# A change to a kernel

A Trainium2 kernel in Tile. Each change is traced through the code before it is run; then its result is given, and at the end why.

## The inputs

From the reference program:

~~~python
D_MODEL = 1024
BATCH = 1
SEQ = 1024
DEPTH = 1
D_SSM = 384
SSM_GROUP = 16
N_SSM_GROUPS = D_SSM // SSM_GROUP
SSM_STATE = 64
POOL_WINDOWS = (2, 4, 8, 16)
N_POOL_GROUPS = len(POOL_WINDOWS)
POOL_GROUP = 64
D_POOL = N_POOL_GROUPS * POOL_GROUP
MAX_WINDOW = max(POOL_WINDOWS)
SGU_HEADS = 6
SGU_HEAD_DIM = 64
D_SGU = SGU_HEADS * SGU_HEAD_DIM
CHUNK = 128
D_MIX = D_SSM + D_POOL + D_SGU
D_IN = D_SSM + D_POOL + 2 * D_SGU
D_FF = ((8 * D_MODEL // 3 + 255) // 256) * 256
EPS = 1e-6
kernel_name = "hybrid_s5_pool_sgu_trunk"
_first_inputs = setup_inputs
_narrow_inputs = setup_inputs
~~~

The reference program's inputs, by name, type and shape:

~~~text
x: float32 [1, 1024, 1024]
g_mix: float32 [1, 1024]
w_in: float32 [1, 1024, 1408]
A_re: float32 [1, 24, 64]
A_im: float32 [1, 24, 64]
log_dt: float32 [1, 24]
B_re: float32 [1, 24, 64, 16]
B_im: float32 [1, 24, 64, 16]
C_re: float32 [1, 24, 16, 64]
C_im: float32 [1, 24, 16, 64]
D_skip: float32 [1, 384]
w_glu: float32 [1, 384, 384]
b_glu: float32 [1, 384]
w_pool: float32 [1, 4, 64, 64]
pool_scale: float32 [1, 256]
sgu_ln_g: float32 [1, 384]
sgu_ln_b: float32 [1, 384]
w_spatial: float32 [1, 6, 128, 128]
b_spatial: float32 [1, 6, 128]
w_out: float32 [1, 1024, 1024]
g_ffn: float32 [1, 1024]
w_gate: float32 [1, 1024, 2816]
w_up: float32 [1, 1024, 2816]
w_down: float32 [1, 2816, 1024]
g_final: float32 [1024]
~~~

## The kernel

This version passes the check below. Lines that stand in the diff are not repeated here, as marked.

~~~python
import math
from contextlib import ExitStack
import numpy as np
import concourse.bass as bass
import concourse.tile as tile
from concourse import mybir
from concourse._compat import with_exitstack
F32 = mybir.dt.float32
F32R = mybir.dt.float32r
I32 = mybir.dt.int32
AF = mybir.ActivationFunctionType
ALU = mybir.AluOpType
PSUM = bass.MemoryType.PSUM
P = 128
D = 1024
NT = 1024
KD = D // P
DFF = 2816
NF = DFF // P
D_SSM = 384
G = 24
CH = 16
NS = 64
L = 8
EPS = 1e-6
WINDOWS = (2, 4, 8, 16)
@with_exitstack
def trunk(ctx: ExitStack, tc: tile.TileContext, A, O, dump=None):
    nc = tc.nc
    V, S, GP, PE, SY = nc.vector, nc.scalar, nc.gpsimd, nc.tensor, nc.sync
    mult, add, sub = ALU.mult, ALU.add, ALU.subtract
    def dbg(name, ap):
        if dump and name in O:
            SY.dma_start(O[name], ap)
# ... lines 35 to 53 stand in the diff
        vh = pool.tile(shape, F32, tag="rs_v", name="rs_v", bufs=2)
        V.tensor_single_scalar(bits, src.bitcast(I32), 1, ALU.logical_shift_right)
        V.tensor_scalar(bits, bits, -1, 0x5F3759DF, mult, add)
        eng.tensor_scalar(vh, src, -0.5, None, mult)
        y = bits.bitcast(F32)
        for it in range(3):
            eng.tensor_tensor(t, y, y, mult)
# ... lines 61 to 67 stand in the diff
    def exp_(dst, x, e):
        k, r, q, s1, s2 = sm("ek"), sm("er"), sm("eq"), sm("es1", I32), sm("es2", I32)
        e.tensor_scalar(x, x, -250.0, 100.0, ALU.max, ALU.min)
        e.tensor_scalar(k, x, 1.4426950408889634, 12582912.0, mult, add)
        e.tensor_scalar(k, k, 12582912.0, None, sub)
        e.scalar_tensor_tensor(r, k, -0.693359375, x, mult, add)
        e.scalar_tensor_tensor(r, k, 2.12194440e-4, r, mult, add)
        e.tensor_scalar(q, r, 1.9875691500e-4, None, mult)
        for c in (1.3981999507e-3, 8.3334519073e-3, 4.1665795894e-2, 1.6666665459e-1, 5.0000001201e-1, 1.0):
            e.scalar_tensor_tensor(q, q, c, r, add, mult)
        e.tensor_scalar(q, q, 1.0, None, add)
        e.tensor_scalar(r, k, -126.0, 127.0, ALU.max, ALU.min)
        e.tensor_tensor(k, k, r, sub)
        e.tensor_scalar(k, k, -126.0, 127.0, ALU.max, ALU.min)
        e.tensor_scalar(s1, r, 127.0, 8388608.0, add, mult)
        e.tensor_scalar(s2, k, 127.0, 8388608.0, add, mult)
        e.tensor_tensor(q, q, s1.bitcast(F32), mult)
        e.tensor_tensor(dst, q, s2.bitcast(F32), mult)
    def sincos(sn, cs, th, e):
        k, r, z, h, m, n, t, u = (sm(x) for x in ("sk", "sr", "sz", "sh", "smm", "snn", "st", "su"))
        RND = 12582912.0
        e.tensor_scalar(k, th, 2.0 / math.pi, RND, mult, add)
        e.tensor_scalar(k, k, RND, None, sub)
        e.scalar_tensor_tensor(r, k, -1.5703125, th, mult, add)
        e.scalar_tensor_tensor(r, k, -4.837512969970703125e-4, r, mult, add)
        e.scalar_tensor_tensor(r, k, -7.54978995489188216e-8, r, mult, add)
        e.tensor_tensor(z, r, r, mult)
        e.tensor_scalar(t, z, -1.9515295891e-4, 8.3321608736e-3, mult, add)
        e.tensor_tensor(t, t, z, mult)
        e.scalar_tensor_tensor(t, t, -1.6666654611e-1, z, add, mult)
        e.tensor_tensor(t, t, r, mult)
        e.tensor_tensor(r, t, r, add)
        e.tensor_scalar(u, z, 2.443315711809948e-5, -1.388731625493765e-3, mult, add)
        e.tensor_tensor(u, u, z, mult)
        e.scalar_tensor_tensor(u, u, 4.166664568298827e-2, z, add, mult)
        e.scalar_tensor_tensor(u, u, -0.5, z, add, mult)
        e.tensor_scalar(u, u, 1.0, None, add)
        e.tensor_scalar(h, k, 0.5, 0.25, mult, sub)
        e.tensor_scalar(h, h, RND, RND, add, sub)
        e.scalar_tensor_tensor(m, h, -2.0, k, mult, add)
        e.tensor_scalar(n, m, -1.0, 1.0, mult, add)
        e.tensor_scalar(t, h, 0.5, 0.25, mult, sub)
        e.tensor_scalar(t, t, RND, RND, add, sub)
        e.scalar_tensor_tensor(h, t, -2.0, h, mult, add)
        e.tensor_scalar(h, h, -2.0, 1.0, mult, add)
        e.tensor_tensor(n, n, h, mult)
        e.tensor_tensor(m, m, h, mult)
        e.tensor_tensor(sn, r, n, mult)
        e.tensor_tensor(t, u, m, mult)
        e.tensor_tensor(sn, sn, t, add)
        e.tensor_tensor(cs, u, n, mult)
        e.tensor_tensor(t, r, m, mult)
# ... lines 120 to 129 stand in the diff
        exp_(dt, ldt, e)
        e.tensor_tensor(th, a_im, dt, mult)
        e.tensor_tensor(mag, a_re, dt, mult)
        exp_(mag, mag, e)
        sincos(sn, cs, th, e)
        e.memset(pw_r[:, 0], 1.0)
        e.memset(pw_i[:, 0], 0.0)
        ar, ai = pw_r[:, 1], pw_i[:, 1]
        e.tensor_tensor(ar, mag, cs, mult)
        e.tensor_tensor(ai, mag, sn, mult)
        e.tensor_tensor(den, a_re, a_re, mult)
        e.tensor_tensor(t, a_im, a_im, mult)
        e.tensor_tensor(den, den, t, add)
        V.reciprocal(den, den)
        e.scalar_tensor_tensor(t, ar, -1.0, a_re, add, mult)
        e.tensor_tensor(u, ai, a_im, mult)
        e.tensor_tensor(t, t, u, add)
        e.tensor_tensor(f_re, t, den, mult)
        e.tensor_tensor(u, ai, a_re, mult)
        e.scalar_tensor_tensor(t, ar, -1.0, a_im, add, mult)
        e.tensor_tensor(u, u, t, sub)
        e.tensor_tensor(u, u, den, mult)
        e.tensor_scalar(f_ims, u, sgn, None, mult)
        t4, u4 = (const.tile([P, 4, G], F32, tag="pt_" + x, name="pt_" + x) for x in "tu")
        for m in (1, 2, 4):
            br = pw_r[:, m:m + 1, :].to_broadcast([P, m, G])
            bi = pw_i[:, m:m + 1, :].to_broadcast([P, m, G])
            sr, si = pw_r[:, 1:m + 1], pw_i[:, 1:m + 1]
            e.tensor_tensor(t4[:, :m], sr, br, mult)
            e.tensor_tensor(u4[:, :m], si, bi, mult)
            e.tensor_tensor(pw_r[:, m + 1:2 * m + 1], t4[:, :m], u4[:, :m], sub)
# ... lines 161 to 245 stand in the diff
            S.activation(xr, xr, AF.Square)
            GP.tensor_tensor(sqs, sqs, xr, add)
# ... lines 248 to 255 stand in the diff
    msq = const.tile([P, 8], F32, tag="msq", name="msq")
    V.tensor_scalar(msq, pq, 1.0 / D, EPS, mult, add)
# ... lines 258 to 266 stand in the diff
    zdram = dram.tile([D_SSM, 8, P], F32, name="zdram")
    zf = [slot([P, 8, P], F32, f"zf{m}") for m in range(3)]
    for m in range(3):
        for h in range(2):
            hs = slice(h * 512, (h + 1) * 512)
# ... lines 272 to 389 stand in the diff
    S.dma_start(wpr, A["wpool"])
    S.dma_start(pinv, A["pinv"])
    S.copy(wph[:, 0], wpr)
    GP.tensor_tensor(wph[:, 1], wpr, wph[:, 0], sub)
    yT = {}
    def yt(k, h):
        if (k, h) not in yT:
            yT[k, h] = slot([P, 2, 512], F32R, f"yT{k}_{h}")
# ... lines 398 to 407 stand in the diff
        else:
# ... lines 409 to 417 stand in the diff
        for h in range(2):
            hs = slice(h * 512, (h + 1) * 512)
            pz = px(f"pl{m}{h}")
            mm3(pz, wph[:, 0, m], wph[:, 1, m], ph[:, hs], pl[:, hs], True, True)
            y = yt(3 + m, h)
            S.mul(y[:, 0], pz, pscale[:, m:m + 1])
# ... lines 424 to 435 stand in the diff
        for i in range(3):
            V.tensor_tensor(gu[:, i * P:(i + 1) * P], gu[:, i * P:(i + 1) * P], mx[i][:, n], mult)
            PE.transpose(pt[:, i * P:(i + 1) * P], gu[:, i * P:(i + 1) * P], ident)
        h, c = n // 4, slice((n % 4) * P, (n % 4) * P + P)
        for i in range(3):
# ... lines 441 to 446 stand in the diff
    def load_wo(k, h):
        raw = pb.tile([P, 512], F32, tag="oraw", name=f"oraw{k}_{h}", bufs=2)
        SY.dma_start(raw, A["w_out"][k * P:(k + 1) * P, h * 512:(h + 1) * 512])
        w = pb.tile([P, 2, 512], F32R, tag="wo", name=f"wo{k}_{h}", bufs=6)
        S.copy(w[:, 0], raw)
        V.tensor_tensor(w[:, 1], raw, w[:, 0], sub)
        return w
    x1 = {}
    def x1v(n, h):
        t = x1[h, n // 2]
        return t[:, n % 2]
    def out_part(ks, first, after=None):
        for h in range(2):
# ... lines 460 to 466 stand in the diff
                for q, k in enumerate(ks):
                    y = yt(k, n // 4)
                    mm3(pz, y[:, 0, c], y[:, 1, c], w[k][:, 0], w[k][:, 1], q == 0, q == len(ks) - 1)
                V.tensor_tensor(x1v(n, h), pz, x1v(n, h), add)
# ... lines 471 to 530 stand in the diff
        SY.dma_start(raw[:, 0:384], A["w_glu"][k * P:(k + 1) * P])
        w = pb.tile([P, 2, 512], F32R, tag="wo", name=f"wg{k}", bufs=6)
        S.copy(w[:, 0, 0:384], raw[:, 0:384])
        V.tensor_tensor(w[:, 1, 0:384], raw[:, 0:384], w[:, 0, 0:384], sub)
        wg.append(w)
    for h in range(2):
        hs = slice(h * 512, (h + 1) * 512)
        for m in range(3):
# ... lines 539 to 553 stand in the diff
    def rms_tok(n, junk):
        ss = vec.tile([P, 2], F32, tag="ss2", name=f"ss{n}", bufs=3)
        r = vec.tile([P, 1], F32, tag="rr", name=f"rr{n}", bufs=3)
        for h in range(2):
            S.activation(junk[:, h], x1v(n, h), AF.Square, accum_out=ss[:, h:h + 1])
        V.tensor_tensor(ss[:, 0:1], ss[:, 0:1], ss[:, 1:2], add)
        V.tensor_scalar(ss[:, 0:1], ss[:, 0:1], 1.0 / D, EPS, mult, add)
        rsqrt(r, ss[:, 0:1], [P, 1], vec, V)
        return r
    def ffn_norm(n):
        hn = slot([P, 2, 512], F32, f"hn{n}")
        r = rms_tok(n, hn)
        for h in range(2):
            V.scalar_tensor_tensor(hn[:, h], x1v(n, h), r, gff[:, h], mult, mult)
        for h in range(2):
            pt = px(f"h2t{n}{h}")
            for q in range(4):
# ... lines 571 to 578 stand in the diff
    pc = ctx.enter_context(tc.tile_pool(name="pc", bufs=1, reuse_waits="tile"))
    psC = ctx.enter_context(tc.tile_pool(name="psC", bufs=1, space=PSUM, reuse_waits="tile"))
    def split_w(src, name):
        raw = pc.tile([P, 1024], F32, tag="raw", name="r" + name, bufs=3)
        SY.dma_start(raw, src)
        hi, lo = slot([P, 1024], F32R, "h" + name), slot([P, 1024], F32R, "l" + name)
        S.copy(hi, raw)
        V.tensor_tensor(lo, raw, hi, sub)
        return hi, lo
    def split_d(src, name):
        raw = pc.tile([P, 1024], F32, tag="raw", name="r" + name, bufs=3)
        SY.dma_start(raw, src)
        hi = pc.tile([P, 1024], F32R, tag="wd", name="h" + name, bufs=4)
        lo = pc.tile([P, 1024], F32R, tag="wd", name="l" + name, bufs=4)
        S.copy(hi, raw)
        V.tensor_tensor(lo, raw, hi, sub)
        return hi, lo
    act = {}
    def gate_up(f):
        w = [split_w(A["w_gu"][f, :, j], f"gu{f}_{j}") for j in range(2)]
        ah, al = slot([P, NT], F32R, f"ah{f}"), slot([P, NT], F32R, f"al{f}")
        act[f] = (ah, al)
        for h in range(2):
            hs = slice(h * 512, (h + 1) * 512)
            pz = [psC.tile([P, 512], F32, tag="pg", name=f"gu{f}{h}{j}", bufs=5) for j in range(2)]
            for j in range(2):
# ... lines 605 to 611 stand in the diff
            S.copy(ah[:, hs], t)
            V.tensor_tensor(al[:, hs], t, ah[:, hs], sub)
    gfin = None
    def down(fs, last):
        w = {f: split_d(A["w_down"][f * P:(f + 1) * P], f"d{f}") for f in fs}
        for n in range(8):
            c = slice(n * P, (n + 1) * P)
            for h in range(2):
                hs = slice(h * 512, (h + 1) * 512)
                pz = psC.tile([P, 512], F32, tag="pd", name=f"d{fs[0]}{n}{h}", bufs=3)
                for q, f in enumerate(fs):
                    ah, al = act[f]
                    mm3(pz, ah[:, c], al[:, c], w[f][0][:, hs], w[f][1][:, hs], q == 0, q == len(fs) - 1)
                V.tensor_tensor(x1v(n, h), pz, x1v(n, h), add)
            if last:
                o = slot([P, 2, 512], F32, f"o{n}")
                r = rms_tok(n, o)
                for h in range(2):
                    V.scalar_tensor_tensor(o[:, h], x1v(n, h), r, gfin[:, h], mult, mult)
                (SY if n % 2 else S).dma_start(O["out"][:, n], o)
    for f in range(NF):
        gate_up(f)
        if f >= 2 and f % 2 == 0:
            down([f - 2, f - 1], False)
    gfin = slot([P, 2, 512], F32, "gfin")
    SY.dma_start(gfin, A["g_final"])
    down([NF - 2, NF - 1], True)
def layout(i):
    f = np.float32
    a = {}
    x = np.asarray(i["x"], f)[0]
    a["xT"] = x.reshape(NT, KD, P).transpose(2, 1, 0)
    a["xtok"] = x.reshape(8, P, D).transpose(1, 0, 2)
    a["w_in"] = i["w_in"][0]
    a["w_out"] = i["w_out"][0]
    a["w_glu"] = i["w_glu"][0]
    wg = i["w_gate"][0].reshape(KD, P, NF, P).transpose(2, 1, 0, 3).reshape(NF, P, 1, KD * P)
    wu = i["w_up"][0].reshape(KD, P, NF, P).transpose(2, 1, 0, 3).reshape(NF, P, 1, KD * P)
    a["w_gu"] = np.concatenate([wg, wu], axis=2)
    a["w_down"] = i["w_down"][0]
    a["g_ffn"] = np.broadcast_to(i["g_ffn"][0].reshape(1, 2, 512), (P, 2, 512))
    a["g_final"] = np.broadcast_to(i["g_final"].reshape(1, 2, 512), (P, 2, 512))
    a["lngb"] = np.broadcast_to(np.stack([i["sgu_ln_g"][0], i["sgu_ln_b"][0]])[None], (P, 2, 384))
    a["wsT"] = i["w_spatial"][0].transpose(2, 0, 1)
    a["mask"] = np.triu(np.ones((P, P), f))
    a["ident"] = np.eye(P, dtype=f)
    pc = np.zeros((P, 32), f)
    pc[:, 0:8] = i["g_mix"][0].reshape(KD, P).T
    pc[:, 8:10] = i["pool_scale"][0].reshape(2, P).T
    pc[:, 10:13] = i["b_glu"][0].reshape(3, P).T
    pc[:, 13:19] = i["b_spatial"][0].T
# ... lines 663 to 668 stand in the diff
    for g in range(4):
        o = (g % 2) * 64
        wp[o:o + 64, g // 2, o:o + 64] = i["w_pool"][0][g]
    a["wpool"] = wp
    are, aim = i["A_re"][0].T, i["A_im"][0].T
    ldt = np.broadcast_to(i["log_dt"][0][None], (P, G))
    a["ssm"] = np.stack([np.concatenate([are, are]), np.concatenate([aim, aim]), ldt], axis=1)
    bre, bim = i["B_re"][0].transpose(1, 0, 2), i["B_im"][0].transpose(1, 0, 2)
    cre, cim = i["C_re"][0].transpose(2, 0, 1), i["C_im"][0].transpose(2, 0, 1)
    a["sB"] = np.stack([np.concatenate(z) for z in ((bre, bim), (bim, bre), (cre, cim), (cim, cre))], axis=1)
    a["dskip"] = np.broadcast_to(i["D_skip"][0].reshape(1, G, CH), (CH, G, CH))
    return {k: np.ascontiguousarray(v, dtype=f) for k, v in a.items()}
def unlayout(o):
    return np.ascontiguousarray(np.asarray(o).transpose(1, 0, 2).reshape(1, NT, D))
def kernel(**inputs):
    import concourse.bacc as _bacc
    from concourse.bass_utils import run_bass_kernel_spmd as _run
    nc = _bacc.Bacc("TRN2", target_bir_lowering=False, num_devices=1)
# ... lines 687 to 693 stand in the diff
~~~

## The check

Each version is built for the chip and then run in the instruction-level simulator with its race detector on. The run must end, and the outputs must be finite and agree with the reference within bounds. A version can fail by a data race, a semaphore race, a deadlock, NaN or inf, wrong values, a read of memory that it has not written, or a refusal by the build. The simulator fills memory that was never written with NaN and refuses most reads of bytes that still belong to an earlier tile. Tile gives a tile its slot at its first write; tiles of one tag take their slots in the order in which the code first writes them, while other ready work may be reordered; a deadlock over slots is found when the kernel is built.

## Change 1, to the kernel above

~~~diff
--- before.py
+++ after.py
@@ -35,19 +35,22 @@
     const = ctx.enter_context(tc.tile_pool(name="const", bufs=1))
     bigp = ctx.enter_context(tc.tile_pool(name="bigp", bufs=1))
     dram = ctx.enter_context(tc.tile_pool(name="dram", bufs=1, space=bass.MemoryType.DRAM))
-    s4 = ctx.enter_context(tc.tile_pool(name="s4", bufs=23))
+    s4 = ctx.enter_context(tc.tile_pool(name="s4", bufs=1))
     def slot(shape, dt, name):
-        return s4.tile(shape, dt, tag="s4", name=name)
+        return s4.tile(shape, dt, tag="s4", name=name, bufs=12)
+    def slot5(shape, dt, name):
+        return s4.tile(shape, dt, tag="s5", name=name, bufs=11)
     ident = const.tile([P, P], F32, tag="ident", name="ident")
     ones = const.tile([P, P], F32, tag="ones", name="ones")
     pcol = const.tile([P, 32], F32, tag="pcol", name="pcol")
     ssm = const.tile([P, 3, G], F32, tag="ssm", name="ssm")
     lngb = const.tile([P, 2, 384], F32, tag="lngb", name="lngb")
     S.dma_start(pcol, A["pcol"])
-    S.dma_start(ident, A["ident"])
     GP.memset(ones, 1.0)
+    warm = const.tile([P, 1], F32, tag="warm", name="warm")
+    S.activation(warm, ones[:, 0:1], AF.Square)
     g_mix, pscale, b_glu, bsp = pcol[:, 0:8], pcol[:, 8:10], pcol[:, 10:13], pcol[:, 13:19]
-    winv, sgn = pcol[:, 19:21], pcol[:, 21:22]
+    winv, sgn, nsgn = pcol[:, 19:21], pcol[:, 21:22], pcol[:, 22:23]
     def rsqrt(dst, src, shape, pool, eng):
         bits = pool.tile(shape, I32, tag="rs_i", name="rs_i", bufs=2)
         t = pool.tile(shape, F32, tag="rs_t", name="rs_t", bufs=2)
@@ -61,7 +64,6 @@
             eng.tensor_tensor(t, t, vh, mult)
             o = dst if it == 2 else y
             eng.scalar_tensor_tensor(o, t, 1.5, y, add, mult)
-    S.dma_start(ssm, A["ssm"])
     a_re, a_im, ldt = ssm[:, 0], ssm[:, 1], ssm[:, 2]
     def sm(name, dt=F32):
         return const.tile([P, G], dt, tag="sm_" + name, name="sm_" + name)
@@ -120,10 +122,12 @@
         e.tensor_tensor(cs, cs, t, sub)
     pw_r = const.tile([P, 9, G], F32, tag="pw_r", name="pw_r")
     pw_i = const.tile([P, 9, G], F32, tag="pw_i", name="pw_i")
-    pw_is = const.tile([P, 9, G], F32, tag="pw_is", name="pw_is")
+    pr_r = const.tile([P, 8, G], F32, tag="pr_r", name="pr_r")
+    pr_is = const.tile([P, 8, G], F32, tag="pr_is", name="pr_is")
     mag8 = sm("mag8")
     f_re, f_ims = sm("fre"), sm("fims")
-    e1c, e1s = sm("e1c"), sm("e1s")
+    ec = const.tile([P, 7, G], F32, tag="ec", name="ec")
+    es = const.tile([P, 7, G], F32, tag="es", name="es")
     def ssm_params(e):
         dt, mag, th = sm("dt"), sm("mag"), sm("th")
         sn, cs, t, u, den = sm("sn"), sm("cs"), sm("t1"), sm("t2"), sm("den")
@@ -161,85 +165,90 @@
             e.tensor_tensor(t4[:, :m], sr, bi, mult)
             e.tensor_tensor(u4[:, :m], si, br, mult)
             e.tensor_tensor(pw_i[:, m + 1:2 * m + 1], t4[:, :m], u4[:, :m], add)
-        e.tensor_scalar(pw_is, pw_i, sgn, None, mult)
+        for t in range(8):
+            e.tensor_copy(pr_r[:, t], pw_r[:, 7 - t])
+            e.tensor_scalar(pr_is[:, t], pw_i[:, 7 - t], sgn, None, mult)
         e.tensor_tensor(mag, mag, mag, mult)
         e.tensor_tensor(mag, mag, mag, mult)
         e.tensor_tensor(mag8, mag, mag, mult)
-        e.tensor_copy(e1c, cs)
-        e.tensor_copy(e1s, sn)
-        for _ in range(3):
-            csquare(e, e1c, e1s)
-    def csquare(e, c, s):
-        t, u = sm("q1"), sm("q2")
+        csquare(e, cs, sn, cs, sn)
+        csquare(e, cs, sn, cs, sn)
+        csquare(e, cs, sn, ec[:, 0], es[:, 0])
+        for q in range(6):
+            csquare(e, ec[:, q], es[:, q], ec[:, q + 1], es[:, q + 1])
+    def csquare(e, c, s, oc, os):
+        t, u, w = sm("q1"), sm("q2"), sm("q3")
         e.tensor_tensor(t, c, c, mult)
         e.tensor_tensor(u, s, s, mult)
-        e.tensor_tensor(s, c, s, mult)
-        e.tensor_scalar(s, s, 2.0, None, mult)
-        e.tensor_tensor(c, t, u, sub)
-        e.tensor_tensor(t, c, c, mult)
-        e.tensor_tensor(u, s, s, mult)
-        e.tensor_tensor(t, t, u, add)
-        e.tensor_scalar(t, t, -0.5, 1.5, mult, add)
-        e.tensor_tensor(c, c, t, mult)
-        e.tensor_tensor(s, s, t, mult)
+        e.scalar_tensor_tensor(w, c, 2.0, s, mult, mult)
+        e.tensor_tensor(t, t, u, sub)
+        e.tensor_tensor(u, t, t, mult)
+        e.tensor_tensor(os, w, w, mult)
+        e.tensor_tensor(u, u, os, add)
+        e.tensor_scalar(u, u, -0.5, 1.5, mult, add)
+        e.tensor_tensor(oc, t, u, mult)
+        e.tensor_tensor(os, w, u, mult)
     G8 = 8
-    def tables(e):
-        tc_, ts_ = [], []
-        tmp = slot([P, G8, 64], F32, "tb_tmp")
-        for i in range(3):
-            c, s = slot([P, G8, P], F32, f"tabc{i}"), slot([P, G8, P], F32, f"tabs{i}")
-            gs = slice(i * G8, (i + 1) * G8)
-            e.memset(c[:, :, 0:1], 1.0)
-            e.memset(s[:, :, 0:1], 0.0)
-            tc_.append(c)
-            ts_.append(s)
-        m = 1
-        while m < P:
-            for i in range(3):
-                gs = slice(i * G8, (i + 1) * G8)
-                c, s = tc_[i], ts_[i]
-                bc = e1c[:, gs].unsqueeze(2).to_broadcast([P, G8, m])
-                bs = e1s[:, gs].unsqueeze(2).to_broadcast([P, G8, m])
-                o = slice(m, 2 * m)
-                e.tensor_tensor(c[:, :, o], c[:, :, 0:m], bc, mult)
-                e.tensor_tensor(tmp[:, :, 0:m], s[:, :, 0:m], bs, mult)
-                e.tensor_tensor(c[:, :, o], c[:, :, o], tmp[:, :, 0:m], sub)
-                e.tensor_tensor(s[:, :, o], s[:, :, 0:m], bc, mult)
-                e.tensor_tensor(tmp[:, :, 0:m], c[:, :, 0:m], bs, mult)
-                e.tensor_tensor(s[:, :, o], s[:, :, o], tmp[:, :, 0:m], add)
-            csquare(e, e1c, e1s)
-            m *= 2
-        for i in range(3):
-            e.tensor_scalar(ts_[i], ts_[i], sgn, -1.0, mult, mult)
-        return tc_, ts_
-    xhl = bigp.tile([P, 2, KD, NT], F32R, tag="big", name="xhl")
+    def tables(i):
+        c, s = slot5([P, G8, P], F32, f"tabc{i}"), slot5([P, G8, P], F32, f"tabs{i}")
+        tb = slot5([P, 2, G8, 64], F32, f"tbt{i}")
+        tmp, tmp2 = tb[:, 0], tb[:, 1]
+        gs = slice(i * G8, (i + 1) * G8)
+        GP.memset(c[:, :, 0:1], 1.0)
+        GP.memset(s[:, :, 0:1], 0.0)
+        for q in range(7):
+            m = 1 << q
+            bc = ec[:, q, gs].unsqueeze(2).to_broadcast([P, G8, m])
+            bs = es[:, q, gs].unsqueeze(2).to_broadcast([P, G8, m])
+            o = slice(m, 2 * m)
+            V.tensor_tensor(c[:, :, o], c[:, :, 0:m], bc, mult)
+            V.tensor_tensor(tmp[:, :, 0:m], s[:, :, 0:m], bs, mult)
+            V.tensor_tensor(c[:, :, o], c[:, :, o], tmp[:, :, 0:m], sub)
+            GP.tensor_tensor(s[:, :, o], s[:, :, 0:m], bc, mult)
+            GP.tensor_tensor(tmp2[:, :, 0:m], c[:, :, 0:m], bs, mult)
+            GP.tensor_tensor(s[:, :, o], s[:, :, o], tmp2[:, :, 0:m], add)
+        S.mul(s, s, nsgn)
+        return c, s
+    xhl = [bigp.tile([P, 2, KD // 2, NT], F32R, tag=f"big{i}", name=f"xhl{i}") for i in range(2)]
+    def xs(hl, k, c):
+        return xhl[k // 4][:, hl, k % 4, c]
     psA = ExitStack()
     ps = psA.enter_context(tc.tile_pool(name="ps", bufs=1, space=PSUM))
     def pm(name, shape=(P, 512)):
-        return ps.tile(list(shape), F32, tag="pm", name=name, bufs=5)
+        return ps.tile(list(shape), F32, tag="pm", name=name, bufs=4)
+    def py(name, shape=(P, 512)):
+        return ps.tile(list(shape), F32, tag="py", name=name, bufs=2)
     def px(name, shape=(P, 512)):
-        return ps.tile(list(shape), F32, tag="px", name=name, bufs=3)
+        return ps.tile(list(shape), F32, tag="px", name=name, bufs=2)
     scA = ExitStack()
     pa = scA.enter_context(tc.tile_pool(name="pa", bufs=1))
     def mm3(out, lh, ll, rh, rl, start, stop):
         PE.matmul(out, lh, rh, start=start, stop=False)
         PE.matmul(out, lh, rl, start=False, stop=False)
         PE.matmul(out, ll, rh, start=False, stop=stop)
-    def load_w(k, c0, n):
-        raw = pa.tile([P, 384], F32, tag="wraw", name=f"wraw{c0}_{k}", bufs=4)
+    def load_w(k, c0, n, e):
+        raw = pa.tile([P, 384], F32, tag="wraw", name=f"wraw{c0}_{k}", bufs=3)
         SY.dma_start(raw[:, :n], A["w_in"][k * P:(k + 1) * P, c0:c0 + n])
         w = pa.tile([P, 2, 384], F32R, tag="w3", name=f"w{c0}_{k}", bufs=8)
         S.copy(w[:, 0, :n], raw[:, :n])
-        GP.tensor_tensor(w[:, 1, :n], raw[:, :n], w[:, 0, :n], sub)
+        e.tensor_tensor(w[:, 1, :n], raw[:, :n], w[:, 0, :n], sub)
         return w
-    zap = [(pm if i < 5 else px)(f"za{i}") for i in range(6)]
+    zap = [(pm if i < 4 else px)(f"za{i}") for i in range(6)]
     sqs = slot([P, NT], F32, "sqs")
+    wt = [slot5([P, G8, P], F32, f"wt{i}") for i in range(3)]
+    par = slot5([P, 2, G, CH], F32, "parB")
+    btmp = slot5([P, 2, G, CH], F32, "btmp")
+    wp, wq = slot5([P, G8, L, CH], F32, "wp"), slot5([P, G8, L, CH], F32, "wq")
     for k in range(KD):
         xr = slot([P, NT], F32, f"xr{k}")
         SY.dma_start(xr, A["xT"][:, k])
-        w = load_w(k, 0, 384)
-        S.activation(xhl[:, 0, k], xr, AF.Copy, scale=g_mix[:, k:k + 1])
-        V.scalar_tensor_tensor(xhl[:, 1, k], xr, g_mix[:, k:k + 1], xhl[:, 0, k], mult, sub)
+        w = load_w(k, 0, 384, V)
+        if k == 0:
+            S.dma_start(ssm, A["ssm"])
+            S.dma_start(ident, A["ident"])
+            S.dma_start(par, A["sB"][:, 0:2])
+        S.activation(xs(0, k, slice(0, NT)), xr, AF.Copy, scale=g_mix[:, k:k + 1])
+        V.scalar_tensor_tensor(xs(1, k, slice(0, NT)), xr, g_mix[:, k:k + 1], xs(0, k, slice(0, NT)), mult, sub)
         if k == 0:
             S.activation(sqs, xr, AF.Square)
         else:
@@ -248,8 +257,8 @@
         for m in range(3):
             for h in range(2):
                 ms, hs = slice(m * P, (m + 1) * P), slice(h * 512, (h + 1) * 512)
-                mm3(zap[m * 2 + h], w[:, 0, ms], w[:, 1, ms], xhl[:, 0, k, hs], xhl[:, 1, k, hs], k == 0, k == KD - 1)
-    pq = px("ssq", (P, 8))
+                mm3(zap[m * 2 + h], w[:, 0, ms], w[:, 1, ms], xs(0, k, hs), xs(1, k, hs), k == 0, k == KD - 1)
+    pq = py("ssq", (P, 8))
     for n in range(8):
         PE.matmul(pq[:, n:n + 1], sqs[:, n * P:(n + 1) * P], ones[:, 0:1], start=True, stop=True)
     rstd = const.tile([P, 8], F32, tag="rstd", name="rstd")
@@ -258,9 +267,9 @@
     rsqrt(rstd, msq, [P, 8], const, V)
     rsb = slot([P, NT], F32, "rsb")
     for hb in range(2):
-        pr = px(f"rsb{hb}")
+        pr = py(f"rsb{hb}")
         for s in range(4):
-            dg = pa.tile([P, P], F32, tag="dg", name=f"dg{hb}{s}", bufs=2)
+            dg = pa.tile([P, P], F32, tag="dg", name=f"dg{hb}{s}", bufs=1)
             V.tensor_scalar(dg, ident, rstd[:, hb * 4 + s:hb * 4 + s + 1], None, mult)
             PE.matmul(pr[:, s * P:(s + 1) * P], ones, dg, start=True, stop=True)
         S.copy(rsb[:, hb * 512:(hb + 1) * 512], pr)
@@ -272,118 +281,116 @@
             o = zf[m].rearrange("p s j -> p j s")[:, h * 64:(h + 1) * 64]
             V.tensor_tensor(o, zap[m * 2 + h].rearrange("p (j s) -> p j s", s=8), rsb[:, hs].rearrange("p (j s) -> p j s", s=8), mult)
         SY.dma_start(zdram[m * P:(m + 1) * P], zf[m])
-    us = []
-    for i in range(3):
-        u = slot([P, G8, P], F32, f"u{i}")
-        for s in range(8):
-            src = zdram[i * P:(i + 1) * P, s].rearrange("(g c) j -> c g j", c=CH)
-            (SY if s % 2 else S).dma_start(u[s * CH:(s + 1) * CH], src)
-        us.append(u)
     ssm_params(V)
-    par = slot([P, 2, G, CH], F32, "parB")
-    S.dma_start(par, A["sB"][:, 0:2])
     bq = const.tile([P, 2, G, CH], F32, tag="bq", name="bq")
-    btmp = slot([P, 2, G, CH], F32, "btmp")
     def bcc(a):
         return a.unsqueeze(2).to_broadcast([P, G, CH])
-    e = GP
+    e = V
     e.tensor_tensor(bq[:, 0], par[:, 0], bcc(f_re), mult)
     e.tensor_tensor(btmp[:, 0], par[:, 1], bcc(f_ims), mult)
     e.tensor_tensor(bq[:, 0], bq[:, 0], btmp[:, 0], add)
     e.tensor_tensor(bq[:, 1], par[:, 1], bcc(f_re), mult)
     e.tensor_tensor(btmp[:, 1], par[:, 0], bcc(f_ims), mult)
     e.tensor_tensor(bq[:, 1], bq[:, 1], btmp[:, 1], sub)
-    wt = []
     for i in range(3):
-        wp, wq = slot([P, G8, L, CH], F32, f"wp{i}"), slot([P, G8, L, CH], F32, f"wq{i}")
         gs = slice(i * G8, (i + 1) * G8)
-        for s in range(L):
-            def bp(t):
-                return t[:, 7 - s, gs].unsqueeze(2).to_broadcast([P, G8, CH])
-            e.tensor_tensor(wp[:, :, s], bq[:, 0, gs], bp(pw_r), mult)
-            e.tensor_tensor(wq[:, :, s], bq[:, 1, gs], bp(pw_is), mult)
-        e.tensor_tensor(wp, wp, wq, add)
-        w = slot([P, G8, P], F32, f"wt{i}")
+        def bb(t):
+            return t[:, gs].unsqueeze(2).to_broadcast([P, G8, L, CH])
+        def bw(t):
+            return t[:, 0:8, gs].rearrange("p t g -> p g t").unsqueeze(3).to_broadcast([P, G8, L, CH])
+        V.tensor_tensor(wp, bb(bq[:, 0]), bw(pr_r), mult)
+        V.tensor_tensor(wq, bb(bq[:, 1]), bw(pr_is), mult)
+        V.tensor_tensor(wp, wp, wq, add)
         for q in range(2):
-            pw = px(f"wtr{i}{q}")
+            pw = py(f"wtr{i}{q}")
             for g in range(4):
                 PE.transpose(pw[:, g * P:(g + 1) * P], wp[:, q * 4 + g].rearrange("p s c -> p (s c)"), ident)
-            S.copy(w[:, q * 4:q * 4 + 4], pw.rearrange("p (g m) -> p g m", g=4))
-        wt.append(w)
-    tabc, tabs = tables(GP)
+            S.copy(wt[i][:, q * 4:q * 4 + 4], pw.rearrange("p (g m) -> p g m", g=4))
+    def load_u(i):
+        u = slot5([P, G8, P], F32, f"u{i}")
+        for s in range(8):
+            src = zdram[i * P:(i + 1) * P, s].rearrange("(g c) j -> c g j", c=CH)
+            (SY if s % 2 else S).dma_start(u[s * CH:(s + 1) * CH], src)
+        return u
+    wb = [load_w(k, 384, 256, GP) for k in range(KD)]
+    ub = [slot([P, NT], F32, f"ub{m}") for m in range(2)]
+    for m in range(2):
+        for h in range(2):
+            pz = pm(f"zb{m}{h}")
+            for k in range(KD):
+                ms, hs = slice(m * P, (m + 1) * P), slice(h * 512, (h + 1) * 512)
+                mm3(pz, wb[k][:, 0, ms], wb[k][:, 1, ms], xs(0, k, hs), xs(1, k, hs), k == 0, k == KD - 1)
+            V.tensor_tensor(ub[m][:, hs], pz, rsb[:, hs], mult)
+    def swap(dst, src):
+        SY.dma_start(dst[0:64], src[64:128])
+        S.dma_start(dst[64:128], src[0:64])
+    def scan_block(i):
+        u = load_u(i)
+        tc_, ts_ = tables(i)
+        h = slot5([P, G8, P], F32, f"h{i}")
+        hs = slot5([P, G8, P], F32, f"hs{i}")
+        GP.memset(h[:, :, 0:1], 0.0)
+        for q in range(2):
+            pxx = py(f"x{i}{q}")
+            for g in range(4):
+                gl = q * 4 + g
+                PE.matmul(pxx[:, g * P:(g + 1) * P], wt[i][:, gl], u[:, gl], start=True, stop=True)
+            S.copy(h[:, q * 4:q * 4 + 4, 1:], pxx.rearrange("p (g m) -> p g m", g=4)[:, :, 0:P - 1])
+        swap(hs, h)
+        V.tensor_tensor(h, h, tc_, mult)
+        V.tensor_tensor(hs, hs, ts_, mult)
+        V.tensor_tensor(h, h, hs, add)
+        for g in range(G8):
+            gg = i * G8 + g
+            V.tensor_tensor_scan(h[:, g], mag8[:, gg:gg + 1].to_broadcast([P, P]), h[:, g], 0.0, mult, add)
+        swap(hs, h)
+        V.tensor_tensor(h, h, tc_, mult)
+        V.tensor_tensor(hs, hs, ts_, mult)
+        V.tensor_tensor(h, h, hs, sub)
+        return h
     wsr = slot([P, 6, P], F32, "wsr")
-    msk = pa.tile([P, P], F32, tag="dg", name="msk", bufs=2)
+    msk = pa.tile([P, P], F32, tag="dg", name="msk", bufs=1)
     S.dma_start(msk, A["mask"])
     S.dma_start(wsr, A["wsT"])
     wsh, wsl = slot([P, 6, P], F32R, "wsh"), slot([P, 6, P], F32R, "wsl")
     GP.tensor_tensor(wsr, wsr, msk.unsqueeze(1).to_broadcast([P, 6, P]), mult)
     S.copy(wsh, wsr)
     GP.tensor_tensor(wsl, wsr, wsh, sub)
-    wb = [load_w(k, 384, 256) for k in range(KD)]
-    ub = [slot([P, NT], F32, f"ub{m}") for m in range(2)]
-    for m in range(2):
-        for h in range(2):
-            pz = pm(f"zb{m}{h}")
-            for k in range(KD):
-                ms, hs = slice(m * P, (m + 1) * P), slice(h * 512, (h + 1) * 512)
-                mm3(pz, wb[k][:, 0, ms], wb[k][:, 1, ms], xhl[:, 0, k, hs], xhl[:, 1, k, hs], k == 0, k == KD - 1)
-            V.tensor_tensor(ub[m][:, hs], pz, rsb[:, hs], mult)
-    def swap(dst, src):
-        SY.dma_start(dst[0:64], src[64:128])
-        S.dma_start(dst[64:128], src[0:64])
-    def scan_block(i, u):
-        h = slot([P, G8, P], F32, f"h{i}")
-        hs = slot([P, G8, P], F32, f"hs{i}")
-        GP.memset(h[:, :, 0:1], 0.0)
-        for q in range(2):
-            pxx = px(f"x{i}{q}")
-            for g in range(4):
-                gl = q * 4 + g
-                PE.matmul(pxx[:, g * P:(g + 1) * P], wt[i][:, gl], u[:, gl], start=True, stop=True)
-            S.copy(h[:, q * 4:q * 4 + 4, 1:], pxx.rearrange("p (g m) -> p g m", g=4)[:, :, 0:P - 1])
-        swap(hs, h)
-        V.tensor_tensor(h, h, tabc[i], mult)
-        V.tensor_tensor(hs, hs, tabs[i], mult)
-        V.tensor_tensor(h, h, hs, add)
-        for g in range(G8):
-            gg = i * G8 + g
-            V.tensor_tensor_scan(h[:, g], mag8[:, gg:gg + 1].to_broadcast([P, P]), h[:, g], 0.0, mult, add)
-        swap(hs, h)
-        V.tensor_tensor(h, h, tabc[i], mult)
-        V.tensor_tensor(hs, hs, tabs[i], mult)
-        V.tensor_tensor(h, h, hs, sub)
-        return h
-    hs_ = [scan_block(i, us[i]) for i in range(3)]
     S.dma_start(lngb, A["lngb"])
-    wv = [load_w(k, 1024, 384) for k in range(KD)]
+    wv = [load_w(k, 1024, 384, GP) for k in range(KD)]
     st6 = const.tile([P, 8, 6], F32, tag="st6", name="st6")
     mv = const.tile([P, 8, 2], F32, tag="mv", name="mv")
-    vh = [slot([P, 8, P], F32R, f"vh{i}") for i in range(3)]
-    vl = [slot([P, 8, P], F32R, f"vl{i}") for i in range(3)]
-    for n in range(8):
-        pz = pm(f"zv{n}")
-        c = slice(n * P, (n + 1) * P)
-        for k in range(KD):
-            mm3(pz[:, 0:384], xhl[:, 0, k, c], xhl[:, 1, k, c], wv[k][:, 0], wv[k][:, 1], k == 0, k == KD - 1)
-        v = pa.tile([P, 384], F32, tag="vt", name=f"vt{n}", bufs=2)
-        lrs = const.tile([P, 1], F32, tag="lrs", name=f"lrs{n}", bufs=2)
-        S.activation(v, pz[:, 0:384], AF.Gelu_apprx_tanh, scale=rstd[:, n:n + 1])
-        V.bn_stats(st6[:, n], v)
-        V.bn_aggr(mv[:, n], st6[:, n])
-        V.tensor_scalar(lrs, mv[:, n, 1:2], EPS, None, add)
-        rsqrt(lrs, lrs, [P, 1], const, V)
-        V.tensor_scalar(v, v, mv[:, n, 0:1], lrs, sub, mult)
-        GP.tensor_tensor(v, v, lngb[:, 0], mult)
-        GP.tensor_tensor(v, v, lngb[:, 1], add)
-        for i in range(3):
-            S.copy(vh[i][:, n], v[:, i * P:(i + 1) * P])
-            V.tensor_tensor(vl[i][:, n], v[:, i * P:(i + 1) * P], vh[i][:, n], sub)
+    lrs = const.tile([P, 8], F32, tag="lrs", name="lrs")
     mx = [slot([P, 8, P], F32, f"mx{i}") for i in range(3)]
-    for h in range(6):
-        pz = px(f"sp{h}")
-        c = slice((h % 2) * 64, (h % 2) * 64 + 64)
-        mm3(pz, wsh[:, h], wsl[:, h], vh[h // 2][:, :, c], vl[h // 2][:, :, c], True, True)
-        S.activation(mx[h // 2][:, :, c], pz.rearrange("p (n d) -> p n d", n=8), AF.Identity, bias=bsp[:, h:h + 1])
+    hs_ = []
+    for b in range(2):
+        vt = [slot([P, 2, 384], F32, f"vt{b}{i}") for i in range(2)]
+        for n in range(4 * b, 4 * b + 4):
+            pz = pm(f"zv{n}")
+            c = slice(n * P, (n + 1) * P)
+            for k in range(KD):
+                mm3(pz[:, 0:384], xs(0, k, c), xs(1, k, c), wv[k][:, 0], wv[k][:, 1], k == 0, k == KD - 1)
+            v = vt[n // 2 % 2][:, n % 2]
+            S.activation(v, pz[:, 0:384], AF.Gelu_apprx_tanh, scale=rstd[:, n:n + 1])
+            V.bn_stats(st6[:, n], v)
+            V.bn_aggr(mv[:, n], st6[:, n])
+        bs = slice(4 * b, 4 * b + 4)
+        V.tensor_scalar(lrs[:, bs], mv[:, bs, 1], EPS, None, add)
+        rsqrt(lrs[:, bs], lrs[:, bs], [P, 4], const, V)
+        vhl = [slot([P, 2, 4, P], F32R, f"vhl{b}{i}") for i in range(3)]
+        for n in range(4 * b, 4 * b + 4):
+            v = vt[n // 2 % 2][:, n % 2]
+            V.scalar_tensor_tensor(v, v, mv[:, n, 0:1], lngb[:, 0], sub, mult)
+            V.scalar_tensor_tensor(v, v, lrs[:, n:n + 1], lngb[:, 1], mult, add)
+            for i in range(3):
+                S.copy(vhl[i][:, 0, n % 4], v[:, i * P:(i + 1) * P])
+                V.tensor_tensor(vhl[i][:, 1, n % 4], v[:, i * P:(i + 1) * P], vhl[i][:, 0, n % 4], sub)
+        for h in range(6):
+            pz = px(f"sp{h}{b}")
+            c = slice((h % 2) * 64, (h % 2) * 64 + 64)
+            mm3(pz[:, 0:256], wsh[:, h], wsl[:, h], vhl[h // 2][:, 0, :, c], vhl[h // 2][:, 1, :, c], True, True)
+            S.activation(mx[h // 2][:, bs, c], pz[:, 0:256].rearrange("p (n d) -> p n d", n=4), AF.Identity, bias=bsp[:, h:h + 1])
+        hs_.append(scan_block(b))
     wpr = pa.tile([P, 2, P], F32, tag="wpr", name="wpr")
     wph = pa.tile([P, 2, 2, P], F32R, tag="wph", name="wph")
     pinv = pa.tile([P, 2, 16], F32, tag="pinv", name="pinv")
@@ -398,10 +405,10 @@
         return yT[k, h]
     def shifted_sum(e, dst, src, d, p0):
         e.tensor_tensor(dst[p0:, d:], src[p0:, d:], src[p0:, 0:NT - d], add)
-        e.tensor_copy(dst[p0:, 0:d], src[p0:, 0:d])
+        V.tensor_copy(dst[p0:, 0:d], src[p0:, 0:d])
     def pool_mix(m):
-        e = GP
         w1, w2 = slot([P, NT], F32, f"pw1_{m}"), slot([P, NT], F32, f"pw2_{m}")
+        e = GP if m else V
         shifted_sum(e, w1, ub[m], 1, 0)
         if m == 0:
             shifted_sum(e, w2, w1, 2, 64)
@@ -409,9 +416,9 @@
             shifted_sum(e, w2, w1, 2, 0)
             shifted_sum(e, w1, w2, 4, 0)
             shifted_sum(e, w2, w1, 8, 64)
-        e.tensor_copy(w2[0:64], w1[0:64])
-        e.tensor_tensor(w2[:, 0:16], w2[:, 0:16], pinv[:, m], mult)
-        V.scalar_tensor_tensor(w2, w2, winv[:, m:m + 1], ub[m], mult, sub)
+        for p, w in ((slice(0, 64), w1), (slice(64, P), w2)):
+            V.tensor_tensor(w[p, 0:16], w[p, 0:16], pinv[p, m], mult)
+            V.scalar_tensor_tensor(w2[p], w[p], winv[p, m:m + 1], ub[m][p], mult, sub)
         ph, pl = slot([P, NT], F32R, f"ph{m}"), slot([P, NT], F32R, f"pl{m}")
         S.copy(ph, w2)
         GP.tensor_tensor(pl, w2, ph, sub)
@@ -424,12 +431,12 @@
             V.scalar_tensor_tensor(y[:, 1], pz, pscale[:, m:m + 1], y[:, 0], mult, sub)
     pool_mix(0)
     pool_mix(1)
-    wu = [load_w(k, 640, 384) for k in range(KD)]
+    wu = [load_w(k, 640, 384, GP) for k in range(KD)]
     for n in range(8):
         pz = pm(f"zu{n}")
         c = slice(n * P, (n + 1) * P)
         for k in range(KD):
-            mm3(pz[:, 0:384], xhl[:, 0, k, c], xhl[:, 1, k, c], wu[k][:, 0], wu[k][:, 1], k == 0, k == KD - 1)
+            mm3(pz[:, 0:384], xs(0, k, c), xs(1, k, c), wu[k][:, 0], wu[k][:, 1], k == 0, k == KD - 1)
         gu = pa.tile([P, 384], F32, tag="vt", name=f"gu{n}", bufs=2)
         S.activation(gu, pz[:, 0:384], AF.Gelu_apprx_tanh, scale=rstd[:, n:n + 1])
         pt = px(f"yc{n}", (P, 384))
@@ -441,6 +448,7 @@
             y = yt(5 + i, h)
             S.copy(y[:, 0, c], pt[:, i * P:(i + 1) * P])
             V.tensor_tensor(y[:, 1, c], pt[:, i * P:(i + 1) * P], y[:, 0, c], sub)
+    hs_.append(scan_block(2))
     scA.close()
     scB = ExitStack()
     pb = scB.enter_context(tc.tile_pool(name="pb", bufs=1, reuse_waits="tile"))
@@ -460,7 +468,7 @@
             w = {k: load_wo(k, h) for k in ks}
             for n in range(8):
                 if first and n % 2 == 0:
-                    x1[h, n // 2] = slot([P, 2, 512], F32, f"x1_{h}_{n // 2}")
+                    x1[h, n // 2] = slot5([P, 2, 512], F32, f"x1_{h}_{n // 2}")
                     SY.dma_start(x1[h, n // 2], A["xtok"][:, n:n + 2, h * 512:(h + 1) * 512])
                 pz = pm(f"wo{h}{n}{int(first)}")
                 c = slice((n % 4) * P, (n % 4) * P + P)
@@ -471,60 +479,60 @@
                 if after and h == 1:
                     after(n)
     out_part([3, 4, 5, 6, 7], True)
-    bigS = bigp.tile([P, 16384], F32, tag="big", name="bigS")
+    bigS = bigp.tile([P, 8192], F32, tag="big0", name="bigS")
     vv = bigS[:, 0:3456].rearrange("p (g t c) -> p g t c", g=G, t=9)
     tt = bigS[:, 3456:6528].rearrange("p (g m) -> p g m", g=G)
-    kall = bigS[0:CH, 6528:9600].rearrange("p (g m) -> p g m", g=G)
-    yg = bigS[:, 9600:12672].rearrange("p (i s c) -> p i s c", i=3, s=8)
-    parc = bigS[:, 12672:13440].rearrange("p (a g c) -> p a g c", a=2, g=G)
-    dsk = bigS[0:CH, 13440:13824].rearrange("p (g c) -> p g c", g=G)
+    vq = bigS[:, 6528:6528 + 1152].rearrange("p (g t c) -> p g t c", g=G8, t=9)
+    kall = bigS[0:CH, 6528:6528 + 1536].rearrange("p (g m) -> p g m", g=G // 2)
+    parc = slot5([P, 2, G, CH], F32, "parC")
+    dsk = slot5([CH, G, CH], F32, "dsk")
     S.dma_start(parc, A["sB"][:, 2:4])
     S.dma_start(dsk, A["dskip"])
     GP.tensor_scalar(parc[:, 0], parc[:, 0], sgn, -1.0, mult, mult)
     for i in range(3):
         gs = slice(i * G8, (i + 1) * G8)
-        vq = slot([P, G8, 4, CH], F32, f"vq{i}")
-        for t in range(9):
-            def bp(a):
-                return a[:, t, gs].unsqueeze(2).to_broadcast([P, G8, CH])
-            GP.tensor_tensor(vv[:, gs, t], parc[:, 0, gs], bp(pw_r), mult)
-            GP.tensor_tensor(vq[:, :, t % 4], parc[:, 1, gs], bp(pw_i), mult)
-            GP.tensor_tensor(vv[:, gs, t], vv[:, gs, t], vq[:, :, t % 4], sub)
+        def bc(t):
+            return t[:, gs].unsqueeze(2).to_broadcast([P, G8, 9, CH])
+        def bw(t):
+            return t[:, :, gs].rearrange("p t g -> p g t").unsqueeze(3).to_broadcast([P, G8, 9, CH])
+        GP.tensor_tensor(vv[:, gs], bc(parc[:, 0]), bw(pw_r), mult)
+        V.tensor_tensor(vq, bc(parc[:, 1]), bw(pw_i), mult)
+        V.tensor_tensor(vv[:, gs], vv[:, gs], vq, sub)
     GP.memset(tt, 0.0)
     GP.tensor_tensor(dsk, dsk, ident[0:CH, 0:CH].unsqueeze(1).to_broadcast([CH, G, CH]), mult)
-    for q in range(6):
-        pk = px(f"k{q}")
-        for g in range(4):
-            gg = q * 4 + g
-            PE.matmul(pk[0:CH, g * P:(g + 1) * P], bq[:, 0, gg], vv[:, gg, 0:8].rearrange("p t c -> p (t c)"), start=True, stop=True)
-        S.copy(kall[:, q * 4:q * 4 + 4], pk[0:CH].rearrange("p (g m) -> p g m", g=4))
-    GP.tensor_tensor(kall[:, :, 0:CH], kall[:, :, 0:CH], dsk, add)
-    for s in range(8):
-        (SY if s % 2 else S).dma_start(tt[s * CH:(s + 1) * CH, :, s * CH:], kall[:, :, 0:P - s * CH])
-    gh, gl_ = [], []
+    for hf in range(2):
+        for q in range(3):
+            pk = py(f"k{hf}{q}")
+            for g in range(4):
+                gg = hf * 12 + q * 4 + g
+                PE.matmul(pk[0:CH, g * P:(g + 1) * P], bq[:, 0, gg], vv[:, gg, 0:8].rearrange("p t c -> p (t c)"), start=True, stop=True)
+            S.copy(kall[:, q * 4:q * 4 + 4], pk[0:CH].rearrange("p (g m) -> p g m", g=4))
+        GP.tensor_tensor(kall[:, :, 0:CH], kall[:, :, 0:CH], dsk[:, hf * 12:hf * 12 + 12], add)
+        for s in range(8):
+            (SY if s % 2 else S).dma_start(tt[s * CH:(s + 1) * CH, hf * 12:hf * 12 + 12, s * CH:], kall[:, :, 0:P - s * CH])
+    gT = bigp.tile([P, 3, 2, NT], F32R, tag="big1", name="gT")
     for i in range(3):
+        u = load_u(i)
+        yg = slot5([P, 8, P], F32, f"yg{i}")
         for q in range(2):
-            py = px(f"y{i}{q}")
+            pyy = py(f"y{i}{q}")
             for g in range(4):
                 g8 = q * 4 + g
                 gg = i * G8 + g8
-                o = py[:, g * P:(g + 1) * P]
-                PE.matmul(o, us[i][:, g8], tt[:, gg], start=True, stop=False)
+                o = pyy[:, g * P:(g + 1) * P]
+                PE.matmul(o, u[:, g8], tt[:, gg], start=True, stop=False)
                 PE.matmul(o, hs_[i][:, g8], vv[:, gg, 1:9].rearrange("p t c -> p (t c)"), start=False, stop=True)
-            ov = yg[:, i].rearrange("p s (g c) -> p g s c", c=CH)[:, q * 4:q * 4 + 4]
-            S.activation(ov, py.rearrange("p (g s c) -> p g s c", g=4, s=8), AF.Gelu_apprx_tanh)
-        h_, l_ = slot([P, NT], F32R, f"gh{i}"), slot([P, NT], F32R, f"gl{i}")
+            ov = yg.rearrange("p s (g c) -> p g s c", c=CH)[:, q * 4:q * 4 + 4]
+            S.activation(ov, pyy.rearrange("p (g s c) -> p g s c", g=4, s=8), AF.Gelu_apprx_tanh)
         for q in range(2):
             pt = px(f"gt{i}{q}")
             for s in range(4):
-                PE.transpose(pt[:, s * P:(s + 1) * P], yg[:, i, q * 4 + s], ident)
+                PE.transpose(pt[:, s * P:(s + 1) * P], yg[:, q * 4 + s], ident)
             pv = pt.rearrange("p (s j) -> p s j", s=4)
-            hv = h_.rearrange("p (j s) -> p s j", s=8)[:, q * 4:q * 4 + 4]
-            lv = l_.rearrange("p (j s) -> p s j", s=8)[:, q * 4:q * 4 + 4]
+            hv = gT[:, i, 0].rearrange("p (j s) -> p s j", s=8)[:, q * 4:q * 4 + 4]
+            lv = gT[:, i, 1].rearrange("p (j s) -> p s j", s=8)[:, q * 4:q * 4 + 4]
             S.copy(hv, pv)
             V.tensor_tensor(lv, pv, hv, sub)
-        gh.append(h_)
-        gl_.append(l_)
     wg = []
     for k in range(3):
         raw = pb.tile([P, 512], F32, tag="oraw", name=f"graw{k}", bufs=2)
@@ -539,15 +547,15 @@
             pz = px(f"glu{h}{m}")
             ms = slice(m * P, (m + 1) * P)
             for k in range(3):
-                mm3(pz, wg[k][:, 0, ms], wg[k][:, 1, ms], gh[k][:, hs], gl_[k][:, hs], k == 0, k == 2)
+                mm3(pz, wg[k][:, 0, ms], wg[k][:, 1, ms], gT[:, k, 0, hs], gT[:, k, 1, hs], k == 0, k == 2)
             t = slot([P, 2, 512], F32, f"glt{h}{m}")
             S.activation(t[:, 0], pz, AF.Sigmoid, bias=b_glu[:, m:m + 1])
-            GP.tensor_tensor(t[:, 1], gh[m][:, hs], gl_[m][:, hs], add)
+            GP.tensor_tensor(t[:, 1], gT[:, m, 0, hs], gT[:, m, 1, hs], add)
             V.tensor_tensor(t[:, 0], t[:, 0], t[:, 1], mult)
             y = yt(m, h)
             S.copy(y[:, 0], t[:, 0])
             V.tensor_tensor(y[:, 1], t[:, 0], y[:, 0], sub)
-    h2T = bigp.tile([P, 2, KD, NT], F32R, tag="big", name="h2T")
+    h2T = [bigp.tile([P, 2, KD // 2, NT], F32R, tag=f"big{i}", name=f"h2T{i}") for i in range(2)]
     gff = slot([P, 2, 512], F32, "gff")
     SY.dma_start(gff, A["g_ffn"])
     vec = const
@@ -571,8 +579,8 @@
                 PE.transpose(pt[:, q * P:(q + 1) * P], hn[:, h, q * P:(q + 1) * P], ident)
             c = slice(n * P, (n + 1) * P)
             pv = pt.rearrange("p (k t) -> p k t", k=4)
-            S.copy(h2T[:, 0, h * 4:h * 4 + 4, c], pv)
-            V.tensor_tensor(h2T[:, 1, h * 4:h * 4 + 4, c], pv, h2T[:, 0, h * 4:h * 4 + 4, c], sub)
+            S.copy(h2T[h][:, 0, :, c], pv)
+            V.tensor_tensor(h2T[h][:, 1, :, c], pv, h2T[h][:, 0, :, c], sub)
     out_part([0, 1, 2], False, after=ffn_norm)
     scB.close()
     psA.close()
@@ -605,7 +613,7 @@
                 hi, lo = w[j]
                 for k in range(KD):
                     ks = slice(k * P, (k + 1) * P)
-                    mm3(pz[j], hi[:, ks], lo[:, ks], h2T[:, 0, k, hs], h2T[:, 1, k, hs], k == 0, k == KD - 1)
+                    mm3(pz[j], hi[:, ks], lo[:, ks], h2T[k // 4][:, 0, k % 4, hs], h2T[k // 4][:, 1, k % 4, hs], k == 0, k == KD - 1)
             t = pc.tile([P, 512], F32, tag="silu", name=f"si{f}{h}", bufs=2)
             S.activation(t, pz[0], AF.Silu)
             V.tensor_tensor(t, t, pz[1], mult)
@@ -663,6 +671,7 @@
     w = np.repeat(np.array(WINDOWS, f), 64).reshape(2, P).T
     pc[:, 19:21] = 1.0 / w
     pc[:64, 21], pc[64:, 21] = -1.0, 1.0
+    pc[:64, 22], pc[64:, 22] = 1.0, -1.0
     a["pcol"] = pc
     a["pinv"] = (w[:, :, None] / np.minimum(np.arange(1, 17)[None, None], w[:, :, None])).astype(f)
     wp = np.zeros((P, 2, P), f)
@@ -687,7 +696,7 @@
     arrays = layout({k: np.asarray(v) for k, v in inputs.items()})
     A = {k: nc.dram_tensor(f"in_{k}", v.shape, mybir.dt.from_np(v.dtype), kind="ExternalInput").ap() for k, v in arrays.items()}
     O = {"out": nc.dram_tensor("out_0_dram", (P, 8, D), F32, kind="ExternalOutput").ap()}
-    with tile.TileContext(nc) as tc:
+    with tile.TileContext(nc, schedule_with_timeline_sim=True) as tc:
         trunk(tc, A, O)
     r = _run(nc, [{f"in_{k}": v for k, v in arrays.items()}], core_ids=[0])
     return unlayout(r.results[0]["out_0_dram"])
~~~

### Trace

1. Hunks, in order.
 - Pool `s4` is split: tag `s4` with 12 bufs, tag `s5` with 11 (one tag of 23 before). `warm` and `nsgn` are new; the `ident` and `ssm` loads move.
 - `pw_is` and `e1c`/`e1s` become `pr_r`, `pr_is`, `ec`, `es`; `csquare` gets separate outputs and scratch `q3`.
 - `tables(i)` works per block, in `s5`. `xhl` becomes two 32 KiB halves, `big0` and `big1`.
 - PSUM: `pm` 4, new `py` 2, `px` 2. `wraw` goes 4 to 3, `dg` 2 to 1.
 - `wt`, `par`, `btmp`, `wp`, `wq`, `u`, `h`, `hs` move to `s5`. The gate branch runs in two halves, with `scan_block(b)` after each and `scan_block(2)` after the `zu` loop.
 - Pool mixing is split by partition halves. `x1` moves to `s5`.
 - `bigS` shrinks to 8192 columns; `parc`, `dsk`, `yg` and a reloaded `u` move to `s5`. `gT` takes `big1`, and `h2T` becomes two halves.
 - `pcol` column 22 is filled; the timeline scheduler is switched on.

2. PSUM: 4 + 2 + 2 = 8 one-bank tiles, the 8 banks the Trainium skill's PSUM page gives. `zap` takes 4 `pm` and 2 `px`, so `ssq` and `rsb` can use `py` while the six groups are open. The count closes.

3. SBUF space. `s4` plus `s5` is still 23 slots of 4 KiB; `big0` plus `big1` is 64 KiB as before. In `const`: `pw_is` −864, `pr_*` +1536, `e1*` −192, `ec`/`es` +1344, `q3` +96, `warm` +4, `lrs` from 8 to 32 bytes +24, total +1948. In `pa`: one `wraw` less is −1536, one `dg` less −512, total −2048. The sum during `pa` falls by 100 bytes before rounding. In the later phase the growth is about 2 KiB beside `pc` (`raw` 12, `wd` 16, `silu` 4 KiB), while `pa` holds 24 KiB of `w3` plus 4.5 of `wraw`, 3 of `vt`, 0.5 of `dg` and over 3 KiB of pool weights, so the `pa` phase is the larger. No refusal is visible here.

4. `csquare(e, cs, sn, cs, sn)` in place: does it destroy an input early? `t`, `u` and `w` read `c` and `s` before `os` is first written, and `oc` and `os` are then formed from `t`, `w` and `u`. The old values are not needed afterwards. Three squarings reach the eighth-step angle in `ec[:, 0]`, and six more fill `ec[:, 1..6]`, the seven that `range(7)` reads.

5. `tables`: q = 0 has m = 1 and writes column 1; q = 3 writes 8..15; q = 6 writes 64..127. `tmp` has 64 columns, enough for m = 64. `s` was scaled by `sgn * -1`; `S.mul(s, s, nsgn)` uses +1 on the lower 64 partitions and −1 above, which equals −`sgn`. Values agree.

6. New operands: `bw(pr_r)` is `[P, 8, 8, 16]`, one partition dimension and three free ones, with zero steps only on inputs. `bw(pw_r)` with 9 taps matches `vv[:, gs]`. `vq` ends at 6528 + 1152 = 7680 and `kall` at 6528 + 1536 = 8064, both inside 8192. They overlap within one tile, so Tile orders them by its access history. GpSimd gets no PSUM operand in these lines.

7. Load moves: `ssm`, `ident` and `par` are written at k = 0 of the first loop, before `ssm_params`, the `dg` products and `bq` read them. `warm` reads `ones` after its memset.

8. Tag `s4`, 12 slots, in the gate half b = 1: `ub` 2, `wsh`, `wsl`, `mx` 3, `vt` 2, `vhl` 3 make exactly 12. Later, in the `zu` loop: `yT` 3 and 4 for two halves take 4, `mx` takes 3, and `yT` 5..7 for h = 0 takes 3, so 10. At n = 4 three more are asked for, 13 in all. Is that a cycle? `yT7_1` waits for an `mx`, whose last reader is the `gu7` multiply. That multiply needs `gu7`'s slot, hence only `gu5`'s transposes into the second `px` bank; nothing there needs `yT7_1`. Other ready work may run ahead, so this place is tight but not a proven cycle.

9. Tag `s5`, 11 slots, first writes in order. `parB`, `btmp`, `wp`, `wq`, `wt0`, `wt1`, `wt2` make 7; `u0`, `tabc0`, `tabs0`, `tbt0` make 11. `h0` then needs a free slot, and `parB` and `btmp` end with `bq`, so `h0` and `hs0` fit. Block 1: `wt1`, `wt2`, `h0` plus `u1`, `tabc1`, `tabs1`, `tbt1`, `h1`, `hs1` is 9. Block 2: `wt2`, `h0`, `h1` plus six is again 9. All three blocks close.

10. After block 2, what stays live? `return h` goes into `hs_`, and each is read only by `PE.matmul(o, hs_[i][:, g8], vv[:, gg, 1:9]...)`. So 3 slots are held until that loop.

11. `out_part([3, 4, 5, 6, 7], True)` runs next. `x1[h, n // 2] = slot5(...)` executes for h = 0, 1 and n = 0, 2, 4, 6: 8 tiles, each first written by its `xtok` load. They are read again in `out_part([0, 1, 2], False, ...)`, in `rms_tok` and in every `down`, so none is released before the end. Held now: 3 + 8 = 11, the whole tag.

12. Next first write in the tag: `S.dma_start(parc, A["sB"][:, 2:4])`, with `parc = slot5(...)`. Can any of the 11 be released for it? The `x1` tiles first need the final residual additions, which need `yT0..2` from the GLU, and so `gT`, which comes from the `y` matmuls. The `h` tiles need those same matmuls. The matmuls read `vv`, written by `GP.tensor_tensor(vv[:, gs], bc(parc[:, 0]), ...)`, and that reads `parc`. So `parc` waits for an `h`, the `h` waits for the `y` matmul, and the matmul waits for `parc`: a closed cycle.

13. Could reordering break it? Tiles of one tag are first written in code order, so `parC` cannot go before the `x1` tiles. No reordering of other work frees an `h` without `vv`. `dsk`, `u` and `yg` would need slots too. Before the change `parc` and `dsk` were slices of `bigS` and took no slot, and the tag had 23 bufs.

14. Remaining places, briefly. `gT` (24 KiB) in `big1` and `bigS` in `big0` wait for `xhl` readers, which end with the `zu` loop. `h2T` halves wait for `bigS` and `gT`, both read before the last norm writes. Pool mixing covers rows 0..63 from `w1` and 64..127 from `w2`, each written beforehand.

15. Weighing: the `s4` pressure in step 8 is possible trouble; the `s5` cycle in step 12 is certain on every schedule. It is a slot deadlock, found when the kernel is built, before any value is computed. The forecast is a deadlock at `parC`.

Verdict before the run: it deadlocks (chance of passing: 3 in 100).

### Result

The version deadlocked.

~~~text
DeadlockException: Deadlock detected!
Tile parC_2372 (needed by I-2374, InstDMACopy from kernel.py::489) is waiting for a slot of tag 's5' of pool 's4' (bufs=11); all of that tag's slots are held by h0_1188, h1_1473, h2_1996, x1_0_0_2058, x1_0_1_2094, x1_0_2_2130, x1_0_3_2166, x1_1_0_2227, x1_1_1_2263, x1_1_2_2299, x1_1_3_2335.
Tile wo0_1_2801 (needed by I-2802, InstTensorCopy from kernel.py::459) is waiting for a slot of tag 'wo' of pool 'pb' (bufs=6); all of that tag's slots are held by wg0_2577, wg1_2582, wg2_2587, wo0_0_2698, wo1_0_2703, wo2_0_2708.
Tile oraw2_1_2809 (needed by I-2810, InstDMACopy from kernel.py::457) is waiting for a slot of tag 'oraw' of pool 'pb' (bufs=2); all of that tag's slots are held by oraw0_1_2799, oraw1_1_2804.
If the tiles on a line above must be live at the same time, raise bufs= for their tag or give some of them another tag.
  line 699, in kernel: with tile.TileContext(nc, schedule_with_timeline_sim=True) as tc:
~~~

## Trying a fix

Step 12 found this fault: parC_2372 waits on 's5' (bufs=11), held by the three h tiles and eight x1 tiles of steps 10 and 11. The 'wo' and 'oraw' waits follow from the stalled GLU. The same slip at dsk, u and yg is mended too.

~~~diff
--- before.py
+++ after.py
@@ -307,6 +307,6 @@
                 PE.transpose(pw[:, g * P:(g + 1) * P], wp[:, q * 4 + g].rearrange("p s c -> p (s c)"), ident)
             S.copy(wt[i][:, q * 4:q * 4 + 4], pw.rearrange("p (g m) -> p g m", g=4))
-    def load_u(i):
-        u = slot5([P, G8, P], F32, f"u{i}")
+    def load_u(i, sl=slot5):
+        u = sl([P, G8, P], F32, f"u{i}")
         for s in range(8):
             src = zdram[i * P:(i + 1) * P, s].rearrange("(g c) j -> c g j", c=CH)
@@ -485,6 +485,6 @@
     vq = bigS[:, 6528:6528 + 1152].rearrange("p (g t c) -> p g t c", g=G8, t=9)
     kall = bigS[0:CH, 6528:6528 + 1536].rearrange("p (g m) -> p g m", g=G // 2)
-    parc = slot5([P, 2, G, CH], F32, "parC")
-    dsk = slot5([CH, G, CH], F32, "dsk")
+    parc = slot([P, 2, G, CH], F32, "parC")
+    dsk = slot([CH, G, CH], F32, "dsk")
     S.dma_start(parc, A["sB"][:, 2:4])
     S.dma_start(dsk, A["dskip"])
@@ -513,6 +513,6 @@
     gT = bigp.tile([P, 3, 2, NT], F32R, tag="big1", name="gT")
     for i in range(3):
-        u = load_u(i)
-        yg = slot5([P, 8, P], F32, f"yg{i}")
+        u = load_u(i, slot)
+        yg = slot([P, 8, P], F32, f"yg{i}")
         for q in range(2):
             pyy = py(f"y{i}{q}")
~~~

Tag s4 holds ten yT tiles, leaving two of 12 slots for parC and dsk; u and yg follow once the first out_part frees yT, which needs nothing from them. No byte is added. Later demand stays within 12: six new yT beside glt, then ten to twelve in the gate_up and down stage, where down can always drain. The risk is a value fault or race in code that the deadlock kept from running. Chance of passing: 82 in 100.

The patched version passed the check.

The run confirms that the four kinds of tile find slots in `s4` and that the later code keeps its values in the simulator; the patched version was not run on a chip. It cures the fault. "ten to twelve" is too narrow: the first `gate_up` asks for six slots. The moves were tested together, not singly. "The same slip" is not shown for `yg`: with `parC`, `dsk` and `u` moved, both `y` tiles of a block fit the two `py` banks, so the block's matmuls could end and release their `h` before `yg` is first written.

## Why change 1 failed

The deciding rule is that Tile gives a slot at first write, in code order within a tag, as the check states. A full tag whose holders all need the asking tile has no way out, whatever other work is reordered. Before the change `parc` and `dsk` were slices of `bigS` and asked for no slot, and `u`, `yg` and `x1` did not share an 11-slot tag.

On a chip. The build stops while the instructions are being ordered, so no program exists and nothing reaches a chip.

The trace in hindsight. Steps 10 to 12 decided it, and they hold. The open doubt of step 8, 13 tiles wanted in the 12 slots of `s4`, is settled: the message lists no `s4` wait, and the patched version keeps those lines and bufs unchanged and passes, so the place is tight without a cycle. The space sum of step 3 and the PSUM count of step 2 are consistent with that pass: the patch changes no `bufs` count and puts no tile larger than 4 KiB in the tag. Step 13's remark that `dsk`, `u` and `yg` would need slots too fits the repair, which moves them with `parC`, though no run left any of them behind.

To carry over. When one shared slot tag is split in two, count for each new tag the tiles that live across phases, at every later first write. If they fill the tag, check whether every holder's last read or write depends, directly or through other waits, on the tile that is asking. One holder that can be released without that tile is enough to let it in.
